# A change to a kernel

A Trainium2 kernel in Tile for eight cores. Each change is traced through the code before it is run; then its result is given, and at the end why.

## The reference

~~~python
import jax, jax.numpy as jnp
from jax import lax
import numpy as np
D_MODEL = 4096
BATCH = 1
SEQ = 256
DEPTH = 1
MEM_LEN = 256
HEAD_DIM = 128
DIL_GROUPS = ((128, 1), (512, 4), (2048, 16))
ATTN_WIDTH = 3 * D_MODEL // 8
CONV_WIDTH = 3 * D_MODEL // 8
XATTN_WIDTH = D_MODEL // 4
MIX_WIDTH = ATTN_WIDTH + CONV_WIDTH + XATTN_WIDTH
N_ATTN_HEADS = ATTN_WIDTH // HEAD_DIM
HEADS_PER_DIL = N_ATTN_HEADS // len(DIL_GROUPS)
N_XATTN_HEADS = 4
XATTN_HEAD_DIM = XATTN_WIDTH // N_XATTN_HEADS
CONV_K = 3
IN_COLS = 4 * ATTN_WIDTH + 4 * CONV_WIDTH + 2 * XATTN_WIDTH
BLOCK = 128
ROPE_THETA = 10000.0
EPS = 1e-6
NEG_INF = -1e30
kernel_name = "hybrid_dilated_conv_memory_layer"
def rms_norm(x, g):
    x32 = x.astype(jnp.float32)
    y = x32 * lax.rsqrt(jnp.mean(x32 * x32, axis=-1, keepdims=True) + EPS)
    return (y * g.astype(jnp.float32)).astype(x.dtype)
def rope(x, pos):
    half = x.shape[-1] // 2
    inv = 1.0 / (ROPE_THETA ** (jnp.arange(half, dtype=jnp.float32) / half))
    ang = pos.astype(jnp.float32)[:, None] * inv[None, :]
    cos = jnp.cos(ang)[:, None, :]
    sin = jnp.sin(ang)[:, None, :]
    x32 = x.astype(jnp.float32)
    x1, x2 = x32[..., :half], x32[..., half:]
    return jnp.concatenate([x1 * cos - x2 * sin, x2 * cos + x1 * sin], axis=-1).astype(x.dtype)
def dilated_window_attention(q, k, v, window, dilation):
    b, s, h, dh = q.shape
    steps = window // dilation
    L = s // dilation
    nb = -(-L // BLOCK)
    Lp = nb * BLOCK
    bd = b * dilation
    def to_sub(t):
        t = t.reshape(b, L, dilation, h, dh).transpose(0, 2, 1, 3, 4).reshape(bd, L, h, dh)
        return jnp.pad(t, ((0, 0), (0, Lp - L), (0, 0), (0, 0)))
    def band(t):
        tp = jnp.pad(t, ((0, 0), (BLOCK, 0), (0, 0), (0, 0))).reshape(bd, nb + 1, BLOCK, h, dh)
        return jnp.concatenate([tp[:, :-1], tp[:, 1:]], axis=2)
    qb = to_sub(q).reshape(bd, nb, BLOCK, h, dh)
    kb = band(to_sub(k))
    vb = band(to_sub(v))
    scores = jnp.einsum('znqhd,znkhd->znhqk', qb, kb,
                        preferred_element_type=jnp.float32) * (dh ** -0.5)
    qi = jnp.arange(BLOCK)[:, None]
    kk = jnp.arange(2 * BLOCK)[None, :]
    dist = qi + BLOCK - kk
    key_pos = (jnp.arange(nb)[:, None, None] - 1) * BLOCK + kk[None]
    valid = (dist >= 0) & (dist <= steps) & (key_pos >= 0)
    scores = jnp.where(valid[None, :, None], scores, NEG_INF)
    lse = jax.nn.logsumexp(scores, axis=-1)
    p = jnp.exp(scores - lse[..., None])
    out = jnp.einsum('znhqk,znkhd->znqhd', p.astype(v.dtype), vb)
    out = out.reshape(b, dilation, Lp, h, dh)[:, :, :L].transpose(0, 2, 1, 3, 4).reshape(b, s, h, dh)
    lse = lse.transpose(0, 1, 3, 2).reshape(b, dilation, Lp, h)[:, :, :L]
    lse = lse.transpose(0, 2, 1, 3).reshape(b, s, h)
    return out, lse
def short_conv(u, w):
    s = u.shape[1]
    up = jnp.pad(u, ((0, 0), (CONV_K - 1, 0), (0, 0)))
    y = up[:, 0:s] * w[0]
    for j in range(1, CONV_K):
        y = y + up[:, j:j + s] * w[j]
    return y
def memory_cross_attention(q, mk, mv):
    scores = jnp.einsum('bshd,bmhd->bhsm', q, mk,
                        preferred_element_type=jnp.float32) * (q.shape[-1] ** -0.5)
    p = jax.nn.softmax(scores, axis=-1)
    return jnp.einsum('bhsm,bmhd->bshd', p.astype(mv.dtype), mv)
def setup_float32(seed: int = 0) -> dict:
    key = jax.random.key(0)
    ks = jax.random.split(key, 10)
    f32 = jnp.float32
    x = jax.random.normal(ks[0], (BATCH, SEQ, D_MODEL), f32)
    mem = jax.random.normal(ks[1], (BATCH, MEM_LEN, D_MODEL), f32)
    pre_norm = 1.0 + 0.05 * jax.random.normal(ks[2], (DEPTH, D_MODEL), f32)
    w_in = jax.random.normal(ks[3], (DEPTH, D_MODEL, IN_COLS), f32) * D_MODEL ** -0.5
    conv_w = jax.random.normal(ks[4], (DEPTH, CONV_K, CONV_WIDTH), f32) * CONV_K ** -0.5
    mem_norm = 1.0 + 0.05 * jax.random.normal(ks[5], (DEPTH, D_MODEL), f32)
    w_mem_kv = jax.random.normal(ks[6], (DEPTH, D_MODEL, 2 * XATTN_WIDTH), f32) * D_MODEL ** -0.5
    w_out = jax.random.normal(ks[7], (DEPTH, MIX_WIDTH, D_MODEL), f32) * MIX_WIDTH ** -0.5
    post_norm = 1.0 + 0.05 * jax.random.normal(ks[8], (DEPTH, D_MODEL), f32)
    return {"x": x, "mem": mem, "pre_norm": pre_norm, "w_in": w_in, "conv_w": conv_w,
            "mem_norm": mem_norm, "w_mem_kv": w_mem_kv, "w_out": w_out,
            "post_norm": post_norm}
def reference_float32(x, mem, pre_norm, w_in, conv_w, mem_norm, w_mem_kv, w_out, post_norm):
    b, s, _ = x.shape
    m_len = mem.shape[1]
    pos = jnp.arange(s)
    mem_pos = jnp.arange(m_len)
    sizes = (ATTN_WIDTH,) * 4 + (CONV_WIDTH,) * 4 + (XATTN_WIDTH,) * 2
    split_pts = [int(c) for c in np.cumsum(sizes)[:-1]]
    for layer in range(DEPTH):
        h = rms_norm(x, pre_norm[layer])
        proj = h @ w_in[layer]
        q_a, k_a, v_a, z_a, u_c, b_c, c_c, z_c, q_x, z_x = jnp.split(proj, split_pts, axis=-1)
        q_a = rope(q_a.reshape(b, s, N_ATTN_HEADS, HEAD_DIM), pos)
        k_a = rope(k_a.reshape(b, s, N_ATTN_HEADS, HEAD_DIM), pos)
        v_a = v_a.reshape(b, s, N_ATTN_HEADS, HEAD_DIM)
        outs, lses = [], []
        for g, (window, dil) in enumerate(DIL_GROUPS):
            sl = slice(g * HEADS_PER_DIL, (g + 1) * HEADS_PER_DIL)
            o, l = dilated_window_attention(q_a[:, :, sl], k_a[:, :, sl], v_a[:, :, sl], window, dil)
            outs.append(o)
            lses.append(l)
        o = jnp.stack(outs, axis=2)
        alpha = jax.nn.softmax(jnp.stack(lses, axis=2), axis=2)
        y_attn = (o * alpha[..., None].astype(o.dtype)).reshape(b, s, ATTN_WIDTH)
        y_attn = y_attn * jax.nn.silu(z_a)
        y_conv = b_c * short_conv(c_c * u_c, conv_w[layer]) * jax.nn.silu(z_c)
        mkv = rms_norm(mem, mem_norm[layer]) @ w_mem_kv[layer]
        mk, mv = jnp.split(mkv, 2, axis=-1)
        mk = rope(mk.reshape(b, m_len, N_XATTN_HEADS, XATTN_HEAD_DIM), mem_pos)
        mv = mv.reshape(b, m_len, N_XATTN_HEADS, XATTN_HEAD_DIM)
        qx = rope(q_x.reshape(b, s, N_XATTN_HEADS, XATTN_HEAD_DIM), pos + m_len)
        y_x = memory_cross_attention(qx, mk, mv).reshape(b, s, XATTN_WIDTH) * jax.nn.silu(z_x)
        y = jnp.concatenate([y_attn, y_conv, y_x], axis=-1) @ w_out[layer]
        x = x + rms_norm(y, post_norm[layer])
    return x
_drawn_inputs = setup_float32
def setup_float32(seed=0):
    import zlib
    import numpy as np
    out = dict(_drawn_inputs(seed))
    spreads = {}
    factors = {'mem_norm': 8.0}
    for name, (base, spread) in spreads.items():
        noise = np.random.default_rng([zlib.crc32(name.encode()), seed]).standard_normal(out[name].shape)
        drawn = base * np.exp(spread * noise) if base else spread * noise
        out[name] = __import__('jax').numpy.asarray(drawn.astype(out[name].dtype))
    for name, factor in factors.items():
        out[name] = (out[name] * factor).astype(out[name].dtype)
    return out
def setup_inputs():
    return {k: jnp.asarray(v).astype(jnp.bfloat16) for k, v in setup_float32(0).items()}
def reference(**inputs):
    out = reference_float32(**{k: v.astype(jnp.float32) for k, v in inputs.items()})
    return jax.tree.map(lambda v: v.astype(jnp.bfloat16), out)
~~~

## The kernel

This version passes the check below. Parts that the changes do not touch are left out, as marked.

~~~python
from contextlib import ExitStack
import ml_dtypes
import numpy as np
import concourse.bass as bass
from concourse import mybir
from concourse.libnrt import (
    PhysicalAddress,
    get_dma_mask_from_physical,
    logical_to_physical_core_id,
)
BF = mybir.dt.bfloat16
F32 = mybir.dt.float32
F16 = mybir.dt.float16
ALU = mybir.AluOpType
ACTF = mybir.ActivationFunctionType
AX = mybir.AxisListType
POOL = mybir.EngineType.Pool
EPS = 1e-6
D = 4096
S = 256
DEPTH_A = 5
DEPTH_B = 4
DEPTH_C = 3
KT = 32
def input_shard_spec():
    chip = ("core_a", "core_b", "hbm")
    return {
        "w_out": (None, None, chip),
        "post_norm": (None, chip),
        "mem": (None, None, chip),
        "mem_norm": (None, chip),
        "w_mem_kv": (None, chip, None),
    }
def _rope_tables():
    def cs(half, pos):
        inv = 1.0 / (10000.0 ** (np.arange(half, dtype=np.float64) / half))
        ang = inv[:, None] * np.asarray(pos, np.float64)[None, :]
        return np.cos(ang), np.sin(ang)
# ... lines 39 to 52 left out
def _masks():
    out = np.zeros((2, 128, 3, S), np.float32)
    j = np.arange(S)[None, :]
    for h in range(2):
        i = np.arange(128)[:, None] + 128 * h
        for g, dil in enumerate((1, 4, 16)):
            d = i - j
            ok = (d >= 0) & (d % dil == 0) & (d // dil <= 128)
            out[h, :, g, :] = np.where(ok, 0.0, -1e30)
    return out.reshape(2, 128, 3 * S)
def _arm_targets(arm, n=4):
    node = arm.node_id_4
    r = arm.logical % 8
    chip = arm.logical - r
    got = {}
    for q in range(n):
        ph = logical_to_physical_core_id(chip + r - r % n + q, node, trn_type="TRN2")
        got[q] = (
            PhysicalAddress.from_phys(ph),
            get_dma_mask_from_physical(int(arm) % 128, ph),
        )
    return r, got
def _split_engines(masks, counts):
    taken, got = 0, []
    for mask, n in zip(masks, counts):
        free = [e for e in range(16) if mask >> e & 1 and not taken >> e & 1][:n]
        assert len(free) == n, (masks, counts)
        m = sum(1 << e for e in free)
        taken |= m
        got.append(m)
    return got
def kernel(tc, ins, outs):
    nc = tc.nc
# ... lines 86 to 89 left out
    w_out = ins["w_out"][0]
    conv_w = ins["conv_w"][0]
    pre = ins["pre_norm"]
    memn = ins["mem_norm"]
    post = ins["post_norm"]
    out = outs[0][0]
# ... lines 96 to 104 left out
    sel_np[1, :, 1] = 0.5
    sel_d = nc.inline_tensor(sel_np, name="sel_tab")
    def core_idx(eng):
        pid = eng.partition_id()
        return eng.snap(pid // 2), eng.snap(pid // 4), eng.snap(pid % 4), eng.snap(pid % 2)
    with ExitStack() as es:
        consts = es.enter_context(tc.sbuf_pool(name="consts", bufs=1))
        wpool = es.enter_context(tc.sbuf_pool(name="wts", bufs=10))
        big = es.enter_context(tc.sbuf_pool(name="big", bufs=1))
        work = es.enter_context(tc.sbuf_pool(name="work", bufs=2))
        one = es.enter_context(tc.sbuf_pool(name="one", bufs=1))
        psum = es.enter_context(tc.psum_pool(name="ps", bufs=6))
        psum_t = es.enter_context(tc.psum_pool(name="pst", bufs=2))
        can1 = one.tile([128, 2816], BF, name="can1")
        can2 = one.tile([128, 2, 2, 2, 128], BF, name="can2")
        yAall = one.tile([128, 8, 5, 128], BF, name="yAall")
        can3 = one.tile([128, 2, 258], BF, name="can3")
        can4 = one.tile([128, 258], BF, name="can4")
        yTall = one.tile([128, 8, 2, 128], BF, name="yTall")
        yHall = one.tile([128, 8, 128], BF, name="yHall")
        mall = big.tile([128, 8, 516], BF, name="mall", tag="f0")
        mmsg = big.tile([128, 8, 516], BF, name="mmsg", tag="f1")
        ces = ExitStack()
        cc = ces.enter_context(
            tc.collective(
                replica_groups=groups,
                shared_outs=[t[:] for t in (can1, can2, can3, can4, yAall, yTall, yHall, mall)],
                sems=8,
            )
        )
        gam = consts.tile([64, 128], BF, name="gam")
        nc.vector.memset(gam[:], 0.0)
        ident = consts.tile([128, 128], BF, name="ident")
        nc.scalar.dma_start(out=ident[:], in_=ident_d[:, :])
        nc.scalar.dma_start(out=gam[0:32, :], in_=pre[0].rearrange("(j p) -> j p", p=128))
        nc.scalar.dma_start(out=gam[32:36, :], in_=memn[0].rearrange("(j p) -> j p", p=128))
        j_s, s_s, m_s, h_s = core_idx(nc.sync)
        j_a, s_a, m_a, h_a = core_idx(nc.scalar)
        mhalf = consts.tile([128, 2], F32, name="mhalf")
        nc.gpsimd.memset(mhalf[:], -0.5)
        gcv = consts.tile([16, 128], BF, name="gcv")
        nc.vector.memset(gcv[:], 0.0)
        for t in range(3):
            nc.scalar.dma_start(
                out=gcv[5 * t : 5 * t + 3, :], in_=conv_w[:, bass.ds(j_a * 384 + t * 128, 128)]
            )
        sel = consts.tile([128, 2], F32, name="sel")
        nc.scalar.dma_start(
            out=sel[:], in_=sel_d[bass.ds(h_a, 1)].rearrange("o p s -> p (o s)")
        )
        xn = [big.tile([128, D], BF, name="xn%d" % t) for t in range(2)]
        mn = one.tile([128, 2, 512], BF, name="mn", tag="mn")
        loads = []
        def load(dst, src, depth):
            ins_ = nc.sync.dma_start(out=dst, in_=src)
            if len(loads) >= depth:
                tc.add_manual_dep(
                    ins_.ins, loads[-depth].ins.name,
                    mybir.DependencyInfo(mybir.DependencyClass.Sync, mybir.DependencyReason.DATA),
                    reason="bounded queue",
                )
            loads.append(ins_)
        m_v = mem.rearrange("(t p) d -> p t d", p=128)
        wa = w_in[:, 0:6144].rearrange("(kt p) (m g s c) -> p kt m g s c", p=128, m=4, g=3, s=2)
# ... lines 169 to 173 left out
        identf = consts.tile([128, 128], F32, name="identf")
        tab = consts.tile([128, 6, S], F32, name="rope")
        tab16 = consts.tile([128, 6, S], F16, name="rope16")
        mask = consts.tile([128, 3 * S], BF, name="mask")
        gpost = consts.tile([128, 512], BF, name="gpost")
        def load_x(c):
            for t in range(2):
                load(
                    xn[t][:, c * 512 : (c + 1) * 512],
                    x[t * 128 : (t + 1) * 128, c * 512 : (c + 1) * 512],
                    DEPTH_A,
                )
        load(mn[:], m_v, DEPTH_A)
        w2 = []
        for c in range(2):
            w = wpool.tile([128, 4, 1024], BF, name="w")
# ... lines 190 to 197 left out
        for c in range(8):
            w = wpool.tile([128, 4, 1024], BF, name="w")
            ks = slice(4 * c, 4 * c + 4)
            for g in range(3):
                load(
                    w[:, :, g * 256 : (g + 1) * 256],
                    wa[:, ks, bass.ds(m_s, 1), g, bass.ds(s_s, 1), :].rearrange(
                        "p k o i d -> p k (o i d)"
                    ), DEPTH_A)
                if g == (1 if c == 0 else 0) and c < 7:
                    load_x(c + 1)
            load(
                w[:, :, 768:1024],
                wx[
                    :, ks, bass.ds(mq_s, 1), bass.ds(s_s, 1), bass.ds(h_s, 1), :
                ].rearrange("p k o i b d -> p k (o i b d)"), DEPTH_A)
            w1.append(w)
            if c == 2:
                load(identf[:], identf_d[:, :], DEPTH_A)
                load(
                    tab16[:, 4:6],
                    rope_d[bass.ds(m_s, 1), 4:6].rearrange("o t p s -> p (o t) s"),
                    DEPTH_A,
                )
            if c == 5:
                load(
                    tab16[:, 0:4],
                    rope_d[bass.ds(m_s, 1), 0:4].rearrange("o t p s -> p (o t) s"),
                    DEPTH_A,
                )
        load(
            mask[:], mask_d[bass.ds(h_s, 1)].rearrange("o p s -> p (o s)"), DEPTH_A)
        w3 = []
        k0 = 0
        while k0 < KT:
            n = min(5, KT - k0)
            w = wpool.tile([128, n, 2, 384], BF, name="w")
            for ka, kb in ((0, 3), (3, 5)) if n > 3 else ((0, n),):
                for q in range(2):
                    load(
                        w[:, ka:kb, q, :],
                        wc[
                            :, k0 + ka : k0 + kb, bass.ds(2 * q + h_s, 1),
                            bass.ds(j_s * 384, 384),
                        ].rearrange("p k o c -> p k (o c)"),
                        DEPTH_B,
                    )
            w3.append(w)
            k0 += n
        load(gpost[:], post[0:1, :].partition_broadcast(128), DEPTH_B)
        w5 = []
        cv = w_out[1536:3072].rearrange("(j t p) c -> p j t c", t=3, p=128)
        rows = [
# ... lines 251 to 255 left out
        for pair in rows:
            w = wpool.tile([128, 8, 512], BF, name="w")
            for e in range(4):
                load(
                    w[:, 2 * e : 2 * e + 2],
                    pair[e // 2][:, 2 * (e % 2) : 2 * (e % 2) + 2, :],
                    DEPTH_C,
                )
            w5.append(w)
        nc.gpsimd.tensor_scalar(gpost[:], gpost[:], float(D) ** 0.5, None, op0=ALU.mult)
        wz = consts.tile([128, 256], BF, name="wz")
        nc.vector.memset(wz[:], 0.0)
        wps = psum_t.tile([128, 256], F32, name="tp")
        for n in range(14):
            nc.tensor.matmul(wps[:], lhsT=wz[:, 0:128], rhs=wz[:], start=True, stop=True)
        gps = psum_t.tile([128, 64], BF, name="tp")
        nc.tensor.transpose(gps[:], gam[:], ident[0:64, 0:64])
        gT = consts.tile([128, 64], F32, name="gT")
        nc.vector.tensor_copy(gT[:], gps[:])
        xT = big.tile([128, KT, S], BF, name="xT")
        def transpose_in(src, c0, dst, g, split=False):
            tp = psum_t.tile([128, 4, S], BF, name="tp")
            for k in range(4):
                for t in range(2):
                    col = c0 + k * 128
                    nc.tensor.transpose(
                        tp[:, k, t * 128 : (t + 1) * 128], src(t)[:, col : col + 128], ident[:]
                    )
            if split:
                for k in range(4):
                    nc.vector.tensor_scalar(
                        dst[:, k], tp[:, k], g[:, k : k + 1], None, op0=ALU.mult
                    )
                return
            nc.vector.tensor_tensor(
                out=dst, in0=tp[:], in1=g.unsqueeze(2).to_broadcast([128, 4, S]), op=ALU.mult
            )
        pe_order = ExitStack()
        pe_order.enter_context(tc.manual_schedule(engines={mybir.EngineType.PE, mybir.EngineType.Activation, mybir.EngineType.DVE}))
        def x_in(c):
            transpose_in(lambda t: xn[t], c * 512, xT[:, 4 * c : 4 * c + 4, :], gT[:, 4 * c : 4 * c + 4])
        def rstd(ss, nm):
            v = one.tile([128, 2], F32, name=nm + "v")
            nc.vector.tensor_scalar(v[:], ss[:], 1.0 / D, EPS, op0=ALU.mult, op1=ALU.add)
            nc.gpsimd.tensor_tensor(out=v[:], in0=v[:], in1=mhalf[:], op=ALU.pow)
            rb = one.tile([128, 2, 128], F32, name=nm + "rb", tag="rb")
            nc.vector.tensor_copy(rb[:], v[:].unsqueeze(2).to_broadcast([128, 2, 128]))
            return rb
        def on_all(rb, nm):
            bps = psum_t.tile([128, S], F32, name="tp")
            for t in range(2):
                nc.tensor.matmul(
                    bps[:, t * 128 : (t + 1) * 128], lhsT=rb[:, t], rhs=identf[:],
                    start=True, stop=True,
                )
            rbc = one.tile([128, S], F32, name=nm + "rbc")
            nc.vector.tensor_copy(rbc[:], bps[:])
            return rbc
        xsp = one.tile([128, 2, 8], F32, name="xsp")
        def x_sq(c):
            for t in range(2):
                junk = one.tile([128, 1024], BF, name="junk", tag="ctz")
                nc.scalar.activation(
                    junk[:, 0:512], xn[t][:, c * 512 : (c + 1) * 512], ACTF.Square,
                    accum_out=xsp[:, t, c : c + 1],
                )
        def th(ap):
            return ap.rearrange("p (t s) -> p t s", t=2)
        def rope_pair(a0, a1, cos, sin, outs_):
            for o, (p, q, op) in enumerate(((a0, a1, ALU.subtract), (a1, a0, ALU.add))):
                t1 = work.tile([128, 2, S], F32, name="t1")
                t2 = work.tile([128, 2, S], F32, name="t2")
                nc.vector.tensor_tensor(out=t1[:, 0], in0=p, in1=cos, op=ALU.mult)
                nc.vector.tensor_tensor(out=t2[:, 0], in0=q, in1=sin, op=ALU.mult)
                nc.vector.tensor_tensor(out=outs_[o], in0=th(t1[:, 0]), in1=th(t2[:, 0]), op=op)
        def group_exchange(dst_tile, moves, recv):
            for arm in tc.SwitchCoreId([POOL], n=256):
# ... lines 333 to 335 left out
                cc.remote_dma_fused(
                    [
                        bass.RemoteDMATransfer(
                            dma_engine_mask=m,
                            srcs=[s_],
                            dsts=[
                                bass.Dst(
                                    d_, rid=tgt[q][0].rid, pnc=tgt[q][0].pnc, write_sem=recv.sem
                                )
                            ],
                            alu_op=bass.HOSTGEN_ALU_COPY,
                        )
                        for (q, d_, s_, _), m in zip(lst, ms)
                    ]
                )
            cc.wait_inc(recv, 16, acquire=[dst_tile[:]])
        def f2(ap):
            return ap.rearrange("p a b -> p (a b)")
        def f3(ap):
            return ap.rearrange("p a b c -> p (a b c)")
        mT = one.tile([128, 4, S], BF, name="mT", tag="mR")
        transpose_in(lambda t: mn[:, t], 0, mT[:], gT[:, 32:36], True)
        for j in range(8):
            ps = psum.tile([128, 2, S], F32, name="acc")
            for k in range(4):
                for u in range(2):
                    col = (j % 4) * 256 + u * 128
                    nc.tensor.matmul(
                        ps[:, u, :], lhsT=w2[j // 4][:, k, col : col + 128], rhs=mT[:, k, :],
                        start=(k == 0 and u == 0), stop=(k == 3), skip_group_check=True,
                    )
            q, s_, b = j // 4, j // 2 % 2, j % 2
            dst = mmsg[:, 4 * s_ + 2 * (1 - q) + b, 0:512]
            if j % 2:
                nc.scalar.copy(dst, ps[:].rearrange("p u s -> p (u s)"))
            else:
                nc.vector.tensor_copy(dst, ps[:].rearrange("p u s -> p (u s)"))
            if j == 5:
                x_in(0)
        ms = one.tile([128, 2], F32, name="ms")
        for t in range(2):
            junk = one.tile([128, 1024], BF, name="junk", tag="ctz")
            nc.scalar.activation(
                junk[:, 0:512], mn[:, t, :], ACTF.Square, accum_out=ms[:, t : t + 1]
            )
        msb = ms[:].unsqueeze(1).to_broadcast([128, 8, 2])
        nc.vector.tensor_copy(mmsg[:, :, 512:514], msb)
        nc.vector.tensor_tensor(
            out=mmsg[:, :, 514:516], in0=msb, in1=mmsg[:, :, 512:514], op=ALU.subtract
        )
        inc = cc.remote_dma_broadcast_einops(
# ... lines 387 to 389 left out
        msum = one.tile([128, 2, S], F32, name="msum", tag="sc")
        mem_rows = {}
        def mem_sum(u):
            nc.vector.tensor_reduce(
                msum[:, u, :],
                mall[:, :, u * S : (u + 1) * S].rearrange("p r s -> p s r"),
                axis=AX.X,
                op=ALU.add,
            )
        def mem_rms():
            mss = one.tile([128, 2], F32, name="mss")
            nc.vector.tensor_reduce(
                mss[:],
                mall[:, :, 512:516].rearrange("p r (a t) -> p t r a", t=2),
                axis=AX.XY,
                op=ALU.add,
            )
            return rstd(mss, "m")
        def mem_tab(rb):
            rm = on_all(rb, "m")
            for q in range(4, 6):
                nc.gpsimd.tensor_tensor(out=tab[:, q, :], in0=tab16[:, q, :], in1=rm[:], op=ALU.mult)
        def mem_rope():
            mM = one.tile([128, 2, 2, 128], BF, name="mM", tag="mn")
            rope_pair(
                msum[:, 0, :], msum[:, 1, :], tab[:, 4, :], tab[:, 5, :],
                [mM[:, :, 0, :], mM[:, :, 1, :]],
            )
            def moves2(m):
                d_ = f3(can2[:, 1 - m // 2])
                return [(2 * (m % 2) + h, d_, f3(mM[:]), 8) for h in range(2)]
            group_exchange(can2, moves2, cc.sems[2])
        acc1 = [psum.tile([128, 2, S], F32, name="acc") for _ in range(4)]
        x_sq(0)
        for c in range(8):
# ... lines 425 to 436 left out
            if c == 6:
                xss = one.tile([128, 2], F32, name="xss")
                nc.vector.tensor_reduce(xss[:], xsp[:], axis=AX.X, op=ALU.add)
                rbx = rstd(xss, "x")
            if c == 7:
                rx = on_all(rbx, "x")
                for q in range(4):
                    nc.gpsimd.tensor_tensor(
                        out=tab[:, q, :], in0=tab16[:, q, :], in1=rx[:], op=ALU.mult
                    )
            steps = [(k, u) for k in range(4) for u in range(8)]
            if c in (0, 7):
                steps = [(k, 2 * v + e) for v in range(4) for k in range(4) for e in range(2)]
            for n_, (k, u) in enumerate(steps):
                if c == 0 and n_ == 8:
                    x_in(1)
                kk = 4 * c + k
                nc.tensor.matmul(
                    acc1[u // 2][:, u % 2, :],
                    lhsT=w1[c][:, k, u * 128 : (u + 1) * 128],
                    rhs=xT[:, kk, :],
                    start=(kk == 0 and u % 2 == 0),
                    stop=(kk == KT - 1),
                    skip_group_check=True,
                )
        mR = one.tile([128, 2, 2, 3, 128], BF, name="mR", tag="mR")
        mX = one.tile([128, 2, 2, 128], BF, name="mX")
        def acc(u):
            return acc1[u // 2][:, u % 2, :]
        for g in range(3):
            t1 = work.tile([128, 2, S], F32, name="t1")
            t2 = work.tile([128, 2, S], F32, name="t2")
            def tb(q, lo, hi):
                return tab[lo:hi, q, :].unsqueeze(1).to_broadcast([hi - lo, 2, S])
            nc.vector.tensor_tensor(out=t1[:], in0=acc1[g][:], in1=tb(0, 0, 128), op=ALU.mult)
            nc.vector.tensor_tensor(
                out=t2[0:64], in0=acc1[g][64:128], in1=tb(1, 0, 64), op=ALU.mult
            )
            nc.vector.tensor_tensor(
                out=t2[64:128], in0=acc1[g][0:64], in1=tb(1, 64, 128), op=ALU.mult
            )
            for a in range(2):
                nc.gpsimd.tensor_tensor(
                    out=mR[:, a, :, g, :], in0=th(t1[:, a]), in1=th(t2[:, a]), op=ALU.add
                )
        rope_pair(
            acc(6), acc(7), tab[:, 2, :], tab[:, 3, :], [mX[:, :, 0, :], mX[:, :, 1, :]]
        )
        cQ, cK, cV = can1[:, 0:384], can1[:, 384:1152], can1[:, 1152:1920]
        cZ, cQX, cZX = can1[:, 1920:2304], can1[:, 2304:2560], can1[:, 2560:2816]
        def moves1(m):
            lst = []
            for q in range(4):
                a, h = divmod(q, 2)
                if m in (1, 2):
                    lst.append((q, cK if m == 1 else cV, f3(mR[:, a]), 3))
                else:
                    lst.append((q, cQ if m == 0 else cZ, f2(mR[:, a, h]), 3))
            for h in range(2):
                lst.append((2 * (m % 2) + h, cQX if m < 2 else cZX, f2(mX[:, h]), 2))
            return lst
        group_exchange(can1, moves1, cc.sems[1])
        yA = one.tile([128, 5, 128], BF, name="yA")
        def softmax(sc_ap, n, scale, nm):
            nmx = one.tile([128, 1], F32, name=nm + "nmx")
            nc.vector.tensor_reduce(nmx[:], sc_ap, axis=AX.X, op=ALU.max, negate=True)
            if scale != 1.0:
                nc.vector.tensor_scalar(nmx[:], nmx[:], scale, None, op0=ALU.mult)
            p = one.tile([128, n], BF, name=nm + "p")
            ssum = one.tile([128, 1], F32, name=nm + "sum")
            nc.scalar.activation(
                p[:], sc_ap, ACTF.Exp, bias=nmx[:], scale=scale, accum_out=ssum[:]
            )
            rs = one.tile([128, 1], F32, name=nm + "rs")
            nc.vector.reciprocal(rs[:], ssum[:])
            dg = one.tile([128, 128], BF, name=nm + "dg")
            nc.vector.tensor_scalar(dg[:], ident[:], rs[:], None, op0=ALU.mult)
            return p, dg
        att = {}
        def self_scores():
# ... lines 517 to 519 left out
            sc = one.tile([128, 3, S], F32, name="sc", tag="sc")
            sps0 = psum.tile([128, 2, S], F32, name="acc")
            sps1 = psum.tile([128, 2, S], F32, name="acc")
# ... lines 523 to 536 left out
            vps = psum_t.tile([128, 6, 128], BF, name="tp")
# ... lines 538 to 540 left out
            vt = one.tile([128, 6, 128], BF, name="vt")
            nc.vector.tensor_copy(vt[:], vps[:])
            att.update(p=p, dg=dg, vt=vt)
        def self_probs():
            p, dg = att["p"], att["dg"]
            pT = one.tile([128, 6, 128], BF, name="pT")
            for half in range(2):
                pps = psum.tile([128, 3, 128], F32, name="acc")
# ... lines 549 to 555 left out
            zz = one.tile([128, 5, 128], F32, name="zz")
# ... lines 557 to 567 left out
        def self_out():
            vt, pT, zz = att["vt"], att["pT"], att["zz"]
            ops = psum.tile([128, 3, 128], F32, name="acc")
# ... lines 571 to 580 left out
        def mem_scores():
# ... lines 582 to 584 left out
            xps = psum.tile([128, S], F32, name="acc")
# ... lines 586 to 592 left out
            mvps = psum_t.tile([128, 4, 128], BF, name="tp")
# ... lines 594 to 596 left out
            mvt = one.tile([128, 4, 128], BF, name="mvt")
            nc.vector.tensor_copy(mvt[:], mvps[:])
            att.update(px=px, dgx=dgx, mvt=mvt)
        def mem_probs():
            px, dgx = att["px"], att["dgx"]
            pxps = psum.tile([128, 2, 128], F32, name="acc")
            for t in range(2):
                nc.tensor.matmul(
                    pxps[:, t, :], lhsT=px[:, t * 128 : (t + 1) * 128], rhs=dgx[:],
                    start=True, stop=True, skip_group_check=True,
                )
            pxT = one.tile([128, 2, 128], BF, name="pxT")
            nc.scalar.copy(pxT[:], pxps[:])
            att.update(pxT=pxT)
        def mem_out():
            mvt, pxT, zz = att["mvt"], att["pxT"], att["zz"]
            oxps = psum.tile([128, 2, 128], F32, name="acc")
# ... lines 614 to 627 left out
        def conv_half(a0, a1, n, nm):
            rb_ = rx[:].unsqueeze(1).to_broadcast([128, n, S])
            bz = one.tile([128, n, S], F32, name="cbz")
            nc.vector.tensor_tensor(out=bz[:], in0=a1, in1=rb_, op=ALU.mult)
            tz = one.tile([128, n, S], F32, name="ctz", tag="ctz")
# ... lines 633 to 638 left out
            pr = one.tile([128, n, 2 + S], BF, name=nm + "pr")
            nc.vector.memset(pr[:, :, 0:2], 0.0)
            nc.vector.tensor_tensor(out=pr[:, :, 2 : 2 + S], in0=a0, in1=bz[:], op=ALU.mult)
            return pr
        def conv_moves(pr, dst, n):
            def moves(m):
                h = m % 2
# ... lines 646 to 658 left out
        def conv_y(src, ts, y):
            for src_, t, y_ in zip(src, ts, y):
                cwt = gcT[:, 5 * t : 5 * t + 3]
                tmp = work.tile([128, 128], F32, name="ccv")
                nc.vector.tensor_scalar(tmp[:], src_[:, 0:128], cwt[:, 0:1], None, op0=ALU.mult)
                for j in (1, 2):
                    nc.vector.scalar_tensor_tensor(
                        out=tmp[:], in0=src_[:, j : j + 128], scalar=cwt[:, j : j + 1], in1=tmp[:],
                        op0=ALU.mult, op1=ALU.add,
                    )
                nc.vector.tensor_tensor(out=y_, in0=tmp[:], in1=src_[:, 130:258], op=ALU.mult)
        gps = psum_t.tile([128, 16], BF, name="tp")
        nc.tensor.transpose(gps[:], gcv[:], ident[0:16, 0:16])
        gcT = consts.tile([128, 16], F32, name="gcT")
        nc.vector.tensor_copy(gcT[:], gps[:])
        acc3 = [psum.tile([128, 2, S], F32, name="acc") for _ in range(2)]
        hooks = {21: self_scores, 24: mem_scores, 28: self_probs, 31: mem_probs}
        for kk in range(KT):
            if kk in hooks:
                hooks[kk]()
            for q in range(2):
                for t in range(2):
                    nc.tensor.matmul(
                        acc3[q][:, t, :],
                        lhsT=w3[kk // 5][:, kk % 5, q, t * 128 : (t + 1) * 128],
                        rhs=xT[:, kk, :],
                        start=(kk == 0 and t == 0),
                        stop=(kk == KT - 1),
                        skip_group_check=True,
                    )
        dT = [can3[:, t] for t in range(2)]
        def conv_T_half():
            prT = conv_half(acc3[0][:], acc3[1][:], 2, "T")
            group_exchange(can3, conv_moves(prT, dT, 2), cc.sems[4])
        def conv_T_out():
            yT = one.tile([128, 2, 128], BF, name="yT")
            conv_y(dT, (0, 1), [yT[:, t] for t in range(2)])
            inc = cc.remote_dma_broadcast_einops(
                yTall[:], yT[:], remote_sem=cc.sems[5], repeat="R p t s -> S p R t s"
            )
            cc.wait_inc(cc.sems[5], inc, acquire=[yTall[:]])
        acc4 = psum.tile([128, 2, S], F32, name="acc")
        hooks = {2: self_out, 4: mem_out, 5: conv_T_half}
        for kk in range(KT):
            if kk in hooks:
                hooks[kk]()
            for q in range(2):
                nc.tensor.matmul(
                    acc4[:, q, :],
                    lhsT=w3[kk // 5][:, kk % 5, q, 256:384],
                    rhs=xT[:, kk, :],
                    start=(kk == 0 and q == 0),
                    stop=(kk == KT - 1),
                    skip_group_check=True,
                )
        prH = conv_half(acc4[:, 0:1, :], acc4[:, 1:2, :], 1, "H")
        group_exchange(can4, conv_moves(prH, [can4[:]], 1), cc.sems[7])
        def conv_H_out():
            yH = one.tile([128, 128], BF, name="yH")
            conv_y([can4[:]], (2,), [yH[:]])
            inc = cc.remote_dma_broadcast_einops(
                yHall[:], yH[:], remote_sem=cc.sems[6], repeat="R p s -> S p R s"
            )
            cc.wait_inc(cc.sems[6], inc, acquire=[yHall[:]])
        conv_T_out()
        conv_H_out()
        po = [psum.tile([128, 512], F32, name="acc") for _ in range(2)]
        def project(t, lo_, hi_):
            order = []
            for kt in range(12):
                order.append((kt // 8, kt % 8, yAall[:, 2 * (kt % 4) + t, kt // 4, :]))
            for kt in range(8):
                order.append(
                    (1 + kt // 4, (4 + kt) % 8, yAall[:, 2 * (kt // 2) + t, 3 + kt % 2, :])
                )
            for u in range(2):
                for j in range(4):
                    order.append((2 + u, 4 * (1 - u) + j, yTall[:, 2 * j + t, u, :]))
            for j in range(4):
                order.append((3, 4 + j, yHall[:, 2 * j + t, :]))
            for n in range(lo_, hi_):
                c, k, lhsT = order[n]
                nc.tensor.matmul(
                    po[t][:], lhsT=lhsT, rhs=w5[c][:, k, :], start=(n == 0), stop=(n == 31)
                )
        project(0, 0, 20)
        project(1, 0, 16)
        project(0, 20, 28)
        ces.close()
        fin = [big.tile([128, 8, 516], BF, name="fin%d" % t, tag="f%d" % t) for t in range(2)]
        ces = ExitStack()
        cc = ces.enter_context(
            tc.collective(replica_groups=groups, shared_outs=[f[:] for f in fin], sems=2)
        )
        def gather(t):
            msg = work.tile([128, 514], BF, name="msg")
            sqj = one.tile([128, 1024], BF, name="junk", tag="ctz")
            pss = work.tile([128, 1], F32, name="pss")
            nc.scalar.activation(sqj[:, 0:512], po[t][:], ACTF.Square, accum_out=pss[:])
            nc.vector.tensor_tensor(out=msg[:, 0:512], in0=po[t][:], in1=gpost[:], op=ALU.mult)
            nc.vector.tensor_copy(msg[:, 512:513], pss[:])
            nc.vector.scalar_tensor_tensor(
                out=msg[:, 513:514], in0=pss[:], scalar=D * EPS / 8, in1=msg[:, 512:513],
                op0=ALU.add, op1=ALU.subtract,
            )
            recv = cc.sems[t]
            for arm in tc.SwitchCoreId([POOL], n=256):
                r, tgt = _arm_targets(arm, 8)
                def send(q, slots, n):
                    pa, mask = tgt[q]
                    ms = _split_engines([mask] * len(slots), [n] * len(slots))
                    cc.remote_dma_fused(
                        [
                            bass.RemoteDMATransfer(
                                dma_engine_mask=m,
                                srcs=[msg[:]],
                                dsts=[
                                    bass.Dst(
                                        fin[t][:, slot, 0:514], rid=pa.rid, pnc=pa.pnc,
                                        write_sem=recv.sem,
                                    )
                                ],
                                alu_op=bass.HOSTGEN_ALU_COPY,
                            )
                            for slot, m in zip(slots, ms)
                        ]
                    )
                send(0, [r], 8)
                if r:
                    for e in range(4):
                        send(r, [2 * e, 2 * e + 1], 8)
            cc.wait_inc(recv, 64, acquire=[fin[t][:]])
        def scale_of(t):
            parts = fin[t][:, :, 512:514]
            v = work.tile([128, 1], F32, name="fv")
            nc.vector.tensor_reduce(v[:], parts, axis=AX.XY, op=ALU.add)
            nc.gpsimd.tensor_tensor(out=v[:], in0=v[:], in1=mhalf[:, 0:1], op=ALU.pow)
            return v
        def store(t, r0, n, ot):
            nc.sync.dma_start(
                out=out[t * 128 : (t + 1) * 128, r0 * 512 : (r0 + n) * 512],
                in_=ot[:, 0:n].rearrange("p r c -> p (r c)"),
            )
        def finish(t, v, r0, n):
            ot = wpool.tile([128, 4, 512], BF, name="w")
            nc.vector.scalar_tensor_tensor(
                out=ot[:, 0:n],
                in0=fin[t][:, r0 : r0 + n, 0:512],
                scalar=v[:],
                in1=xn[t][:, r0 * 512 : (r0 + n) * 512].rearrange("p (r c) -> p r c", r=n),
                op0=ALU.mult,
                op1=ALU.add,
            )
            store(t, r0, n, ot)
        def finish_pe(t, v, r0, n):
            dv = one.tile([128, 128], BF, name="dv")
            nc.vector.tensor_scalar(dv[:], ident[:], v[:], None, op0=ALU.mult)
            ot = wpool.tile([128, 4, 512], BF, name="w")
            for r in range(r0, r0 + n):
                ps = psum.tile([128, 512], F32, name="acc")
                nc.tensor.matmul(
                    ps[:], lhsT=ident[:], rhs=xn[t][:, r * 512 : (r + 1) * 512],
                    start=True, stop=False,
                )
                nc.tensor.matmul(
                    ps[:], lhsT=dv[:], rhs=fin[t][:, r, 0:512], start=False, stop=True
                )
                nc.scalar.copy(ot[:, r - r0], ps[:])
                if (r - r0) % 2:
                    nc.sync.dma_start(
                        out=out[t * 128 : (t + 1) * 128, (r - 1) * 512 : (r + 1) * 512],
                        in_=ot[:, r - r0 - 1 : r - r0 + 1].rearrange("p r c -> p (r c)"),
                    )
        project(0, 28, 32)
        gather(0)
        project(1, 16, 32)
        gather(1)
        for t in range(2):
            v = scale_of(t)
            finish_pe(t, v, 4, 4)
            finish(t, v, 0, 2)
            finish(t, v, 2, 2)
# ... lines 841 to 843 left out
~~~

## The check

Each version is built for the chip and then run in the instruction-level simulator with its race detector on. The run must end, and the outputs must be finite and agree with the reference within bounds. A version can fail by a data race, a semaphore race, a deadlock, NaN or inf, wrong values, a read of memory that it has not written, or a refusal by the build. The simulator fills memory that was never written with NaN and refuses most reads of bytes that still belong to an earlier tile. Tile gives a tile its slot at its first write; tiles of one tag take their slots in the order in which the code first writes them, while other ready work may be reordered; a deadlock over slots is found when the kernel is built. The race detector takes semaphore waits and drains, with what follows from them, as order. Queue order serves between TensorE's matmuls and transposes, except in the row-tile case below; on another engine it does not order a compute instruction's write after an earlier compute instruction's read, whatever the distance. It also counts as data races, when nothing orders them, two engines on one PSUM bank and 32-partition quadrant, reads included; two matmuls from different row tiles of one tiling mode into one bank and quadrant; and two Pool instructions in which different Q7 cores both read or both write the same 16 partitions, the cores being counted from each operand's start partition. A wait on an engine's compute instruction covers its earlier compute instructions. Most reads of SBUF or PSUM bytes last written under another tensor's name are refused, padding included.

## Change 1, to the kernel above

~~~diff
--- before.py
+++ after.py
@@ -132,32 +132,34 @@
                 sems=8,
             )
         )
-        gam = consts.tile([64, 128], BF, name="gam")
-        nc.vector.memset(gam[:], 0.0)
+        gam = consts.tile([32, 128], BF, name="gam")
+        gmm = consts.tile([4, 128], BF, name="gmm")
         ident = consts.tile([128, 128], BF, name="ident")
+        nc.scalar.dma_start(out=gmm[:], in_=memn[0].rearrange("(j p) -> j p", p=128))
         nc.scalar.dma_start(out=ident[:], in_=ident_d[:, :])
-        nc.scalar.dma_start(out=gam[0:32, :], in_=pre[0].rearrange("(j p) -> j p", p=128))
-        nc.scalar.dma_start(out=gam[32:36, :], in_=memn[0].rearrange("(j p) -> j p", p=128))
+        nc.scalar.dma_start(out=gam[:], in_=pre[0].rearrange("(j p) -> j p", p=128))
+        eps = consts.tile([128, 1], F32, name="eps")
+        nc.gpsimd.memset(eps[:], EPS)
         j_s, s_s, m_s, h_s = core_idx(nc.sync)
-        j_a, s_a, m_a, h_a = core_idx(nc.scalar)
+        j_p, s_p, m_p, h_p = core_idx(nc.gpsimd)
         mhalf = consts.tile([128, 2], F32, name="mhalf")
         nc.gpsimd.memset(mhalf[:], -0.5)
         gcv = consts.tile([16, 128], BF, name="gcv")
         nc.vector.memset(gcv[:], 0.0)
         for t in range(3):
-            nc.scalar.dma_start(
-                out=gcv[5 * t : 5 * t + 3, :], in_=conv_w[:, bass.ds(j_a * 384 + t * 128, 128)]
+            nc.gpsimd.dma_start(
+                out=gcv[5 * t : 5 * t + 3, :], in_=conv_w[:, bass.ds(j_p * 384 + t * 128, 128)]
             )
         sel = consts.tile([128, 2], F32, name="sel")
-        nc.scalar.dma_start(
-            out=sel[:], in_=sel_d[bass.ds(h_a, 1)].rearrange("o p s -> p (o s)")
+        nc.gpsimd.dma_start(
+            out=sel[:], in_=sel_d[bass.ds(h_p, 1)].rearrange("o p s -> p (o s)")
         )
         xn = [big.tile([128, D], BF, name="xn%d" % t) for t in range(2)]
         mn = one.tile([128, 2, 512], BF, name="mn", tag="mn")
         loads = []
         def load(dst, src, depth):
             ins_ = nc.sync.dma_start(out=dst, in_=src)
-            if len(loads) >= depth:
+            if len(loads) >= 10:
                 tc.add_manual_dep(
                     ins_.ins, loads[-depth].ins.name,
                     mybir.DependencyInfo(mybir.DependencyClass.Sync, mybir.DependencyReason.DATA),
@@ -262,16 +264,18 @@
                     DEPTH_C,
                 )
             w5.append(w)
-        nc.gpsimd.tensor_scalar(gpost[:], gpost[:], float(D) ** 0.5, None, op0=ALU.mult)
         wz = consts.tile([128, 256], BF, name="wz")
         nc.vector.memset(wz[:], 0.0)
         wps = psum_t.tile([128, 256], F32, name="tp")
-        for n in range(14):
+        for n in range(17):
             nc.tensor.matmul(wps[:], lhsT=wz[:, 0:128], rhs=wz[:], start=True, stop=True)
-        gps = psum_t.tile([128, 64], BF, name="tp")
-        nc.tensor.transpose(gps[:], gam[:], ident[0:64, 0:64])
-        gT = consts.tile([128, 64], F32, name="gT")
-        nc.vector.tensor_copy(gT[:], gps[:])
+        def per_partition(src, n, nm):
+            ps = psum_t.tile([128, n], BF, name="tp")
+            nc.tensor.transpose(ps[:], src[:], ident[0:n, 0:n])
+            dst = consts.tile([128, n], F32, name=nm)
+            nc.vector.tensor_copy(dst[:], ps[:])
+            return dst
+        gmT = per_partition(gmm, 4, "gmT")
         xT = big.tile([128, KT, S], BF, name="xT")
         def transpose_in(src, c0, dst, g, split=False):
             tp = psum_t.tile([128, 4, S], BF, name="tp")
@@ -354,7 +358,10 @@
         def f3(ap):
             return ap.rearrange("p a b c -> p (a b c)")
         mT = one.tile([128, 4, S], BF, name="mT", tag="mR")
-        transpose_in(lambda t: mn[:, t], 0, mT[:], gT[:, 32:36], True)
+        transpose_in(lambda t: mn[:, t], 0, mT[:], gmT[:], True)
+        for n in range(3):
+            nc.tensor.matmul(wps[:], lhsT=wz[:, 0:128], rhs=wz[:], start=True, stop=True)
+        gT = per_partition(gam, 32, "gT")
         for j in range(8):
             ps = psum.tile([128, 2, S], F32, name="acc")
             for k in range(4):
@@ -722,8 +729,9 @@
             cc.wait_inc(cc.sems[6], inc, acquire=[yHall[:]])
         conv_T_out()
         conv_H_out()
-        po = [psum.tile([128, 512], F32, name="acc") for _ in range(2)]
-        def project(t, lo_, hi_):
+        PARTS = ((0, 384), (384, 512))
+        po = [[psum.tile([128, b - a], F32, name="acc") for a, b in PARTS] for _ in range(2)]
+        def project(t, lo_, hi_, parts=(0, 1)):
             order = []
             for kt in range(12):
                 order.append((kt // 8, kt % 8, yAall[:, 2 * (kt % 4) + t, kt // 4, :]))
@@ -738,9 +746,11 @@
                 order.append((3, 4 + j, yHall[:, 2 * j + t, :]))
             for n in range(lo_, hi_):
                 c, k, lhsT = order[n]
-                nc.tensor.matmul(
-                    po[t][:], lhsT=lhsT, rhs=w5[c][:, k, :], start=(n == 0), stop=(n == 31)
-                )
+                for i in parts:
+                    nc.tensor.matmul(
+                        po[t][i][:], lhsT=lhsT, rhs=w5[c][:, k, slice(*PARTS[i])],
+                        start=(n == 0), stop=(n == 31),
+                    )
         project(0, 0, 20)
         project(1, 0, 16)
         project(0, 20, 28)
@@ -751,30 +761,30 @@
             tc.collective(replica_groups=groups, shared_outs=[f[:] for f in fin], sems=2)
         )
         def gather(t):
-            msg = work.tile([128, 514], BF, name="msg")
+            msg = work.tile([128, 516], BF, name="msg")
             sqj = one.tile([128, 1024], BF, name="junk", tag="ctz")
-            pss = work.tile([128, 1], F32, name="pss")
-            nc.scalar.activation(sqj[:, 0:512], po[t][:], ACTF.Square, accum_out=pss[:])
-            nc.vector.tensor_tensor(out=msg[:, 0:512], in0=po[t][:], in1=gpost[:], op=ALU.mult)
-            nc.vector.tensor_copy(msg[:, 512:513], pss[:])
-            nc.vector.scalar_tensor_tensor(
-                out=msg[:, 513:514], in0=pss[:], scalar=D * EPS / 8, in1=msg[:, 512:513],
-                op0=ALU.add, op1=ALU.subtract,
-            )
+            for i, (a, b) in enumerate(PARTS):
+                nc.scalar.activation(
+                    sqj[:, a:b], po[t][i][:], ACTF.Square,
+                    accum_out=msg[:, 512 + 2 * i : 514 + 2 * i].bitcast(F32),
+                )
+                nc.vector.tensor_tensor(
+                    out=msg[:, a:b], in0=po[t][i][:], in1=gpost[:, a:b], op=ALU.mult
+                )
             recv = cc.sems[t]
             for arm in tc.SwitchCoreId([POOL], n=256):
                 r, tgt = _arm_targets(arm, 8)
-                def send(q, slots, n):
+                def send(q, slots, n, width):
                     pa, mask = tgt[q]
                     ms = _split_engines([mask] * len(slots), [n] * len(slots))
                     cc.remote_dma_fused(
                         [
                             bass.RemoteDMATransfer(
                                 dma_engine_mask=m,
-                                srcs=[msg[:]],
+                                srcs=[msg[:, 0:width]],
                                 dsts=[
                                     bass.Dst(
-                                        fin[t][:, slot, 0:514], rid=pa.rid, pnc=pa.pnc,
+                                        fin[t][:, slot, 0:width], rid=pa.rid, pnc=pa.pnc,
                                         write_sem=recv.sem,
                                     )
                                 ],
@@ -783,16 +793,17 @@
                             for slot, m in zip(slots, ms)
                         ]
                     )
-                send(0, [r], 8)
+                send(0, [r], 8, 516)
                 if r:
                     for e in range(4):
-                        send(r, [2 * e, 2 * e + 1], 8)
+                        send(r, [2 * e, 2 * e + 1], 8, 4)
             cc.wait_inc(recv, 64, acquire=[fin[t][:]])
         def scale_of(t):
-            parts = fin[t][:, :, 512:514]
+            parts = fin[t][:, :, 512:516].bitcast(F32)
             v = work.tile([128, 1], F32, name="fv")
             nc.vector.tensor_reduce(v[:], parts, axis=AX.XY, op=ALU.add)
-            nc.gpsimd.tensor_tensor(out=v[:], in0=v[:], in1=mhalf[:, 0:1], op=ALU.pow)
+            nc.scalar.activation(v[:], v[:], ACTF.Sqrt, scale=1.0 / D, bias=eps[:])
+            nc.vector.reciprocal(v[:], v[:])
             return v
         def store(t, r0, n, ot):
             nc.sync.dma_start(
@@ -831,7 +842,8 @@
                     )
         project(0, 28, 32)
         gather(0)
-        project(1, 16, 32)
+        project(1, 16, 32, (0,))
+        project(1, 16, 32, (1,))
         gather(1)
         for t in range(2):
             v = scale_of(t)
~~~

### Trace

1. Hunks in diff order.
 - Setup: `gam` becomes [32,128], and a new `gmm` [4,128] and `eps` [128,1] appear. The `gcv` and `sel` loads move from the ACT queue to the Pool queue, with `j_p`, `h_p`.
 - `load`: the guard becomes `len(loads) >= 10`, still indexing `loads[-depth]`.
 - The `gpost` scaling goes. Warm-up matmuls go from 14 to 17. `per_partition` makes `gmT` and later `gT` in tag "tp" (2 slots).
 - The mem transpose uses `gmT`, followed by three more matmuls into `wps`, then `gT`.
 - `po` becomes four PSUM tiles of tag "acc" (6 slots), 384 and 128 columns wide; `project` takes `parts`.
 - `gather`: `msg` is 516 wide, fp32 sums are written through a bitcast, and `send` gains `width`: 516 to core 0, 4 for the self sends.
 - `scale_of`: bitcast read, Sqrt on ACT, reciprocal on DVE.
 - `project(1, 16, 32)` is split by part.

2. Are all bytes of `gam` and `gmm` written before the transposes? `pre[0]` rearranged gives 4096/128 = 32 rows, so `gam[:]` is full. `memn[0]` is sharded over eight, 512/128 = 4 rows, so `gmm[:]` is full. The removed memset covered only the 28 padding rows of the old tile, which no longer exist. The transposes use `ident[0:4, 0:4]` and `ident[0:32, 0:32]`. Outputs are [128,4] and [128,32] bf16, even counts, so the paired 2-byte transpose writes land in place.

3. Pool loads: `gcv` is memset on DVE, then DMA'd in rows 0-2, 5-7 and 10-12 at columns `j_p * 384 + t * 128`. Tile orders DVE write before DMA write. No dtype cast is involved, and plain copies are legal from Pool. Whether `j_a` or `h_a` is used in a left-out line cannot be seen; nothing printed uses it any more.

4. `load`: at the eleventh load `len(loads)` is 10, and `loads[-5]` is the sixth load. Depths 4 and 3 index later ones. Every edge points backwards, so no cycle arises; only the first ten loads run free.

5. Can the "tp" slots lock? `wps` takes one slot and stays live until its last three matmuls. `gmm`'s `ps` takes the other, is read by `tensor_copy`, and is released. The mem `tp` takes that freed slot. Then the three `wps` matmuls run, `wps` is released, and `gam`'s `ps` can enter. Slots come from a free pool, so the mem `tp` need not wait for `wps`. `gT` is written ahead of `x_in(0)` at `j == 5`.

6. `po`: first writes come as `po[0][0]`, `po[0][1]` in `project(0, 0, 20)`, then the two of `po[1]`. That is 4 of 6 banks, with earlier "acc" tiles finished. `start=(n == 0)` clears only its own bank, since each tile has one. For t=1, n runs 0-15 with both parts, then 16-31 for part 0, then 16-31 for part 1: each part gets 32 terms, with stop at 31. `finish_pe(0)` needs four "acc" tiles: two are free, and the others come from `po[0]` after `gather(0)` reads it. ACT and DVE issue both gathers earlier, so this closes.

7. `msg` and the arithmetic: `msg[:, 512:514].bitcast(F32)` starts at byte 1024, and the next at 1028, both multiples of 4. Columns 0-383, 384-511, 512-513 and 514-515 are all written before the send reads 0-515. In `fin` a row is 516·2 = 1032 bytes, divisible by 4, so `fin[t][:, :, 512:516].bitcast(F32)` is [128,8,2]. The reduction sums 16 partials. sqrt(sum/D + EPS) and its reciprocal equal the old sqrt(D)·(sum + D·EPS)^-0.5, which matches dropping the `gpost` factor. `eps` is written by a Pool memset under its own name. DVE and ACT reading one `po` bank is serialised by Tile's bank tracking.

8. Semaphore totals: core 0 gets one send from each r = 0..7, at 8 engines each, 64. Core r ≠ 0 gets 4 trips × 2 slots × 8 = 64 from `send(r, [2 * e, 2 * e + 1], 8, 4)`. `wait_inc(recv, 64, ...)` is met on every core.

9. Which bytes of `fin` do those sends write? On core 0, slots 0-7 each get columns 0-515, complete. On core 3, say, `send(0, [3], 8, 516)` goes to core 0. The local sends are e=0: slots 0,1; e=1: slots 2,3; e=3: slots 6,7. Each has `srcs=[msg[:, 0:width]]` and dst `fin[t][:, slot, 0:width]` with width 4. So on core 3 each slot has columns 0-3 written, bytes 0-7 of 1032, and columns 4-515 are not. Before the change the self sends wrote 0:514, exactly what the readers took.

10. Does core 3 read the rest? `for t in range(2): v = scale_of(t)` stands outside any core switch. Its `tensor_reduce` reads `fin[t][:, :, 512:516]` in all eight slots, and `finish_pe` reads `fin[t][:, r, 0:512]`. Could something else have written these bytes under `fin`? `fin0` has tag "f0" and `fin1` tag "f1", the slots of `mall` and `mmsg`, which are [128,8,516] too. The bytes at 512:516 last came from the mem broadcast into `mall` and from DVE's `mmsg` writes. No printed line rewrites them as `fin`. `acquire=[fin[t][:]]` on the wait names the whole tile for ordering but moves no data.

11. The old bytes are finite, so NaN is not the first sign. The read itself is of bytes belonging to an earlier tile, which the check refuses. It occurs first in `scale_of(0)` on a core other than 0. Lines 841 to 843 are left out and come after this use. The one doubt is whether the acquire also hands over the bytes in the simulator's books; nothing printed says so, and the Trainium skill does not say.

12. Weighing: slots, PSUM groups, alignment, semaphore totals and the rescaled norm close. One fault stands and is certain on every schedule: on cores 1-7 the self sends fill 4 of 516 columns, while `scale_of` reads columns 512-515. The forecast is a refused read of another tile's data at that `tensor_reduce`. Were stale bytes admitted, core 0 would still be right.

Verdict before the run: it reads memory that it has not written, or goes out of bounds (chance of passing: 24 in 100).

### Result

The version produced NaN or inf.

~~~text
concourse.bass_interp.WorkerFailure: Worker process crashed during simulation: 1 (exit code 1), 2 (exit code 1), 4 (exit code 1), 6 (exit code 1)
Worker 1 raised bass_rust.NonfiniteError: msg_2334 has 1 nan elements, 0.0015140503875968993%
(The other workers' errors are in this exception's `raised`, and on stderr.)
~~~

## Trying a fix

The message reports one NaN in `msg_2334`, raised by worker 1. At 0.00151404 percent, that is one of 66048 elements, or 128 x 516: the whole bf16 `msg`. Change 1 writes fp32 sums through `accum_out=msg[:, 512 + 2 * i : 514 + 2 * i].bitcast(F32)`. Checked as bf16, the low half of a finite sum can have all exponent bits set and count as NaN. The repair here puts finite bf16 values in all four columns. A leading part and a remainder per sum, added in `scale_of`, supply this. A second slip is mended: on cores 1-7 the self sends of width 4 leave `fin` columns 4-515 unwritten, though every core reads them.

~~~diff
--- before.py
+++ after.py
@@ -764,12 +764,17 @@
             msg = work.tile([128, 516], BF, name="msg")
             sqj = one.tile([128, 1024], BF, name="junk", tag="ctz")
+            pss = work.tile([128, 2], F32, name="pss")
             for i, (a, b) in enumerate(PARTS):
                 nc.scalar.activation(
                     sqj[:, a:b], po[t][i][:], ACTF.Square,
-                    accum_out=msg[:, 512 + 2 * i : 514 + 2 * i].bitcast(F32),
+                    accum_out=pss[:, i : i + 1],
                 )
                 nc.vector.tensor_tensor(
                     out=msg[:, a:b], in0=po[t][i][:], in1=gpost[:, a:b], op=ALU.mult
                 )
+            nc.vector.tensor_copy(msg[:, 512:514], pss[:])
+            nc.vector.tensor_tensor(
+                out=msg[:, 514:516], in0=pss[:], in1=msg[:, 512:514], op=ALU.subtract
+            )
             recv = cc.sems[t]
             for arm in tc.SwitchCoreId([POOL], n=256):
@@ -797,8 +802,8 @@
                 if r:
                     for e in range(4):
-                        send(r, [2 * e, 2 * e + 1], 8, 4)
+                        send(r, [2 * e, 2 * e + 1], 8, 516)
             cc.wait_inc(recv, 64, acquire=[fin[t][:]])
         def scale_of(t):
-            parts = fin[t][:, :, 512:516].bitcast(F32)
+            parts = fin[t][:, :, 512:516]
             v = work.tile([128, 1], F32, name="fv")
             nc.vector.tensor_reduce(v[:], parts, axis=AX.XY, op=ALU.add)
~~~

Every column of `msg` then holds a finite bf16 number, and `scale_of` adds 32 values per row to the same total within bf16-pair rounding. Full-width self sends write all 516 columns of every slot, while the semaphore count stays 64. The new `pss` tile takes two fp32 values per partition in each of two slots, little beyond the earlier kernel's space. The remaining risk is a fault elsewhere in change 1, such as the moved loads or the "tp" slots, hidden by the NaN. Chance of passing: 86 in 100.

The patched version was refused by the build.

~~~text
ValueError: Not enough space for pool "one" with 54.78125 kb per partition, max_allocated=0 in MemoryType.SB. There was 54.71875 kb per partition left
Pool allocated at kernel.py:115
~~~

### A second try, on top of the first

The run does not test the first cause: the patch fell short on space, so the build refused it before simulation. Pool "one" needs 54.78125 kb per partition and 54.71875 kb are left, a gap of 0.0625 kb or 64 bytes. The first try's only new SBUF allocation is `pss` in `work`, which has `bufs=2`. Each [128, 2] fp32 slot holds 8 bytes and is padded to 32, so two take exactly the missing 64. The sums need storage without new slots. `scale_of` already has "fv" in `work`, one fp32 value also padded to 32 bytes. Both shapes fit that slot. Naming the new tile "fv" reuses its two slots, since the sums are last read in `gather`, before `scale_of` first writes `v`.

~~~diff
--- before.py
+++ after.py
@@ -764,5 +764,5 @@
             msg = work.tile([128, 516], BF, name="msg")
             sqj = one.tile([128, 1024], BF, name="junk", tag="ctz")
-            pss = work.tile([128, 2], F32, name="pss")
+            pss = work.tile([128, 2], F32, name="fv")
             for i, (a, b) in enumerate(PARTS):
                 nc.scalar.activation(
~~~

The SBUF total returns to that of change 1, which was built and reached simulation. First writes under "fv" run in code order: both gathers' sums, then both `v` tiles, each of the latter waiting only for reads that its gather finishes earlier, so no slot deadlock arises. `v` is written before it is read. The message stays finite and the self sends stay full. What remains is a hidden fault elsewhere in change 1. Chance of passing: 86 in 100.

The patched version passed the check.

The run confirms that the patched version fits and passes; it was not run on a chip. The patch removes what the message reports: `msg` now holds real bf16 values. For that NaN it satisfies the checker only, since the copy needs no such values. It gives up two parts of the change, the sums sent as fp32 and the self sends of width 4. No run tested the wider self sends alone, so the second slip, that the narrow sends needed mending for this check, is not proven. No other printed place needs the repair.

## Why change 1 failed

The rule that decides the case is that an operand is tested for finiteness in its own dtype. It is inferred from the message's element count and agrees with the passing run. Before the change, columns 512 and 513 held true bf16 values from `tensor_copy` and a subtract, hence finite.

On a chip the copy moves bytes that `scale_of` reads back as fp32, so only the checker objects to the NaN.

The refusal between the two runs has its own rule: without `offset=`, a new tag takes its own slots, in this kernel one for each of the pool's `bufs`, while tiles of one tag share them.

The trace in hindsight. The forecast was wrong, and by another cause: step 12 chose a refused read in `scale_of`, while the run stopped at `msg`.

Step 7 was nearest, but weighed only alignment and coverage of the bitcast, not the dtype in which the send reads those bytes.

False steps:
- Step 2, "covered only the 28 padding rows": the memset wrote all 64 rows of `gam`; 28 is the number that no load rewrote.
- Step 9, the list of local sends: `range(4)` also gives e=2 with slots 4,5, which the list leaves out; all eight slots get columns 0-3.
- Step 11, "NaN is not the first sign": it was.
- Step 12, "One fault stands": the fp32 bits in a bf16 tile are another.

The column count of step 9 holds: the self sends of change 1 fill 4 of 516 columns. Whether the read of the rest would be refused was not run alone, and the results do not settle it, nor the doubt about `acquire`. The patched version sends all 516 columns to every slot, so it does not have that read.

To carry over. When a change packs fp32 values into a bf16 tile through a bitcast, check the dtype of every later operand over those bytes, copies included: a low half read as bf16 can be a NaN to the simulator.
